# A change to a kernel

A Trainium2 kernel in raw Bass. Each change is traced through the code before it is run; then its result is given, and at the end why.

## The inputs

From the reference program:

~~~python
D_MODEL = 2048
BATCH = 1
SEQ = 256
DEPTH = 2
CHUNK = 64
N_MIXERS = 2
N_ATTN_LAYERS = (DEPTH + 1) // 2
N_SGU_LAYERS = DEPTH // 2
HEAD_DIM = 64
N_HEADS = D_MODEL // HEAD_DIM
N_KV_HEADS = 4
GROUP = N_HEADS // N_KV_HEADS
Q_WIDTH = N_HEADS * HEAD_DIM
KV_WIDTH = N_KV_HEADS * HEAD_DIM
QKV_WIDTH = Q_WIDTH + 2 * KV_WIDTH
WINDOW = 128
WINDOW_CHUNKS = WINDOW // CHUNK
BAND = WINDOW_CHUNKS * CHUNK
ROT_DIM = HEAD_DIM // 4
ROPE_THETA = 500000.0
NEG_INF = -1e30
SGU_BLOCK = 128
SGU_WIDTH = D_MODEL
SGU_GROUPS = 8
SGU_GROUP_DIM = SGU_WIDTH // SGU_GROUPS
D_FF = 4 * D_MODEL
NORM_EPS = 1e-6
POS_OFFSET_MAX = 65536
kernel_name = "hybrid_swa_sink_gmlp_trunk"
_drawn_inputs = setup_inputs
def setup_inputs(seed: int = 0) -> dict:
    key = jax.random.key(seed)
    ks = jax.random.split(key, 16)
    f32 = jnp.float32
    x = jax.random.normal(ks[0], (BATCH, SEQ, D_MODEL), f32)
    offsets = jax.random.randint(ks[1], (BATCH, 1), 0, POS_OFFSET_MAX, dtype=jnp.int32)
    positions = offsets + jnp.arange(SEQ, dtype=jnp.int32)[None, :]
    norm_gains = 1.0 + 0.05 * jax.random.normal(ks[2], (DEPTH, 4, D_MODEL), f32)
    attn_w_qkv = jax.random.normal(ks[3], (N_ATTN_LAYERS, D_MODEL, QKV_WIDTH), f32) * D_MODEL ** -0.5
    attn_w_o = jax.random.normal(ks[4], (N_ATTN_LAYERS, Q_WIDTH, D_MODEL), f32) * Q_WIDTH ** -0.5
    attn_sinks = jax.random.normal(ks[5], (N_ATTN_LAYERS, N_HEADS), f32)
    sgu_w_in = jax.random.normal(ks[6], (N_SGU_LAYERS, D_MODEL, 2 * SGU_WIDTH), f32) * D_MODEL ** -0.5
    sgu_ln_g = 1.0 + 0.05 * jax.random.normal(ks[7], (N_SGU_LAYERS, SGU_WIDTH), f32)
    sgu_ln_b = 0.02 * jax.random.normal(ks[8], (N_SGU_LAYERS, SGU_WIDTH), f32)
    sgu_w_s = jax.random.normal(ks[9], (N_SGU_LAYERS, SGU_GROUPS, SGU_BLOCK, SGU_BLOCK), f32) * SGU_BLOCK ** -0.5
    sgu_b_s = 0.1 * jax.random.normal(ks[10], (N_SGU_LAYERS, SGU_GROUPS, SGU_BLOCK), f32)
    sgu_w_out = jax.random.normal(ks[11], (N_SGU_LAYERS, SGU_WIDTH, D_MODEL), f32) * SGU_WIDTH ** -0.5
    mlp_w_up = jax.random.normal(ks[12], (DEPTH, D_MODEL, D_FF), f32) * D_MODEL ** -0.5
    mlp_w_down = jax.random.normal(ks[13], (DEPTH, D_FF, D_MODEL), f32) * D_FF ** -0.5
    return {"x": x, "positions": positions, "norm_gains": norm_gains,
            "attn_w_qkv": attn_w_qkv, "attn_w_o": attn_w_o, "attn_sinks": attn_sinks,
            "sgu_w_in": sgu_w_in, "sgu_ln_g": sgu_ln_g, "sgu_ln_b": sgu_ln_b,
            "sgu_w_s": sgu_w_s, "sgu_b_s": sgu_b_s, "sgu_w_out": sgu_w_out,
            "mlp_w_up": mlp_w_up, "mlp_w_down": mlp_w_down}
def setup_inputs(seed=0):
    import zlib
    import numpy as np
    out = dict(_drawn_inputs(seed))
    spreads = {}
    factors = {'attn_sinks': 6.809, 'sgu_ln_b': 5.769}
    for name, (base, spread) in spreads.items():
        noise = np.random.default_rng([zlib.crc32(name.encode()), seed]).standard_normal(out[name].shape)
        drawn = base * np.exp(spread * noise) if base else spread * noise
        out[name] = __import__('jax').numpy.asarray(drawn.astype(out[name].dtype))
    for name, factor in factors.items():
        out[name] = (out[name] * factor).astype(out[name].dtype)
    return out
~~~

## The kernel

This version passes the check below. Parts that the changes do not touch are left out, as marked.

~~~python
import math
from contextlib import ExitStack, contextmanager
import numpy as np
import concourse.bass as bass
from concourse import mybir
F32 = mybir.dt.float32
F32R = mybir.dt.float32r
I32 = mybir.dt.int32
ALU = mybir.AluOpType
ACT = mybir.ActivationFunctionType
AX_X = mybir.AxisListType.X
P = 128
SEQ = 256
TOK = SEQ // P
D = 2048
KB = D // P
COL = 512
NB = D // COL
SLAB_KB = 2
SLAB = SLAB_KB * COL
RAW_SLOTS = 4
SLOTS = 8
LEAD = 3
PAIRS = KB // SLAB_KB // 2
QUARTERS = 4
HEADS, HD, KVH = 32, 64, 4
GROUP = HEADS // KVH
PAIRED = GROUP // 2
CHUNK = 64
ROT = HD // 4
HALF = ROT // 2
THETA = 500000.0
SG = 8
# ... lines 34 to 40 stand in the diff
B_U, B_OUT = B_V + NB, B_V + 2 * NB
B_MLP1 = B_V + 3 * NB
BLOCKS = B_MLP1 + 2 * NB * QUARTERS
T_MLP0 = 2 * UNITS
T_V = T_MLP0 + 2 * NB * QUARTERS
T_U = T_V + UNITS
T_MLP1 = T_U + 2 * NB + UNITS
# ... lines 48 to 53 left out
class Chain:
    def __init__(self, eng, sem):
        self.eng, self.sem, self.n = eng, sem, 0
    def link(self, ins):
        self.n = self.n + 1
        ins.then_inc(self.sem, 1)
        self.eng.wait_ge(self.sem, self.n)
    @contextmanager
    def loop(self, start, end, links):
        before = self.n
# ... lines 64 to 67 left out
def trunk(nc, x, positions, gains, w_qkv, w_o, sinks, w_in, ln_g, ln_b, w_s, b_s, w_out, w_up, w_down, out):
    ctx = ExitStack()
    with ctx:
        def sb(name, shape, dt=F32):
            return ctx.enter_context(nc.sbuf_tensor(name, shape, dt))
# ... lines 73 to 78 left out
        a_hi = sb("a_hi", [P, KB, SEQ], F32R)
        a_lo = sb("a_lo", [P, KB, SEQ], F32R)
        b_hi = sb("b_hi", [P, KB, SEQ], F32R)
        b_lo = sb("b_lo", [P, KB, SEQ], F32R)
        w_raw = sb("w_raw", [P, RAW_SLOTS, SLAB])
        w_hi = sb("w_hi", [P, SLOTS, SLAB], F32R)
        w_lo = sb("w_lo", [P, SLOTS, SLAB], F32R)
        gain = sb("gain", [P, D])
        s = sb("s", [P, TOK, COL])
        work = sb("work", [P, 3072])
# ... lines 89 to 94 stand in the diff
        pre_ssq = sb("pre_ssq", [P, 2, TOK])
        sum_sq = sb("sum_sq", [P, TOK])
        mean_sq = sb("mean_sq", [P, TOK])
        root = sb("root", [P, TOK])
        r_in = sb("r_in", [P, TOK])
        r_out = sb("r_out", [P, TOK])
# ... lines 101 to 131 left out
        acc = [bank("acc0"), bank("acc1")]
        tb = [bank("t0"), bank("t1")]
# ... lines 134 to 137 left out
        x_landed = [sem(f"x_landed{i}") for i in range(NB)]
# ... lines 139 to 144 left out
        out_stored = sem("out_stored")
        consts_made = sem("consts_made")
        hi_made = sem("hi_made")
        lo_made = sem("lo_made")
        slab_used = sem("slab_used")
        half_done = sem("half_done")
        acc_free = sem("acc_free")
        t_filled = sem("t_filled")
        t_hi = sem("t_hi")
        t_lo = sem("t_lo")
        h_ready = sem("h_ready")
        squared = sem("squared")
        y_squared = sem("y_squared")
        y_scaled = sem("y_scaled")
        norm_sum = sem("norm_sum")
        norm_mean = sem("norm_mean")
        norm_root = sem("norm_root")
        norm_done = sem("norm_done")
# ... lines 163 to 187 left out
        out_ready = sem("out_ready")
        dve_chain = sem("dve_chain")
        block = ctx.enter_context(nc.Block())
        def at_least(eng, sem_, value):
            if not isinstance(value, int) or value > 0:
                eng.wait_ge(sem_, value)
        def product_done(eng, blk, t):
            if t == 0:
                eng.wait_ge(half_done, blk + 1)
            else:
                eng.wait_ge(slab_used, (blk + 1) * (2 * PAIRS))
# ... lines 199 to 203 left out
        def _(sp):
            def load_x(c):
                sp.dma_start(h[:, :, c * COL:(c + 1) * COL],
                             x[0].rearrange("(t p) n -> p t n", p=P)[:, :, c * COL:(c + 1) * COL]
                             ).then_inc(x_landed[c], 16)
# ... lines 209 to 234 left out
            with sp.Fori(0, NB) as j:
                load_block(j + B_V, w_in[0], j * COL + D)
            with sp.Fori(0, NB) as j:
                load_block(j + B_U, w_in[0], j * COL)
# ... lines 239 to 249 stand in the diff
            pool.wait_ge(consts_made, 1)
            nc.gpsimd.affine_select(out=ident[:, :], in_=ident[:, :], compare_op=ALU.not_equal, fill=1.0,
                                    base=0, pattern=[[-1, P]], channel_multiplier=1).then_inc(consts_made, 1)
# ... lines 253 to 255 left out
            def load_row(n, dst, row):
                pool.dma_start(dst, row.partition_broadcast(P)).then_inc(row_landed[n], 16)
            load_row(0, gain[:, :], gains[0, 1])
            pool.dma_start(bs_rows[:, :], b_s[0]).then_inc(ws_landed, 16)
            pool.wait_ge(y_scaled, 2 * NB)
# ... lines 261 to 263 left out
            pool.wait_ge(y_scaled, 4 * NB)
            load_row(2, gain[:, :], ln_g[0])
            pool.dma_start(ws_raw, w_s[0].rearrange("g i j -> i g j")).then_inc(ws_landed, 16)
            pool.wait_ge(normed, 2 * NB)
            load_row(4, gain[:, :], gains[1, 1])
            pool.wait_ge(y_scaled, 6 * NB)
# ... lines 270 to 328 stand in the diff
                for pair in range(PAIRS):
                    for half in range(TOK):
                        multiply(blk, x_hi, x_lo, pair, half)
# ... lines 332 to 369 left out
            def attend(g, in_o=False):
# ... lines 371 to 378 left out
                    hooks[2, 1] += [lambda: transpose_p(g, 1), lambda: weigh_v(g, 1),
                                    lambda: pe.wait_ge(o_lo, 2 * KVH)]
                else:
# ... lines 382 to 394 stand in the diff
                        plain_block(blk, a_hi, a_lo)
# ... lines 396 to 403 stand in the diff
                            pe.wait_ge(t_lo, q * (2 * NB) + (use0 + UNITS + 2 * NB))
                        for half in range(TOK):
                            multiply(blk, b_hi, b_lo, pair, half)
# ... lines 407 to 414 stand in the diff
            first_block(B_KV, 0, first_layer=True)
            def transpose_k(t):
                pe.wait_ge(rotated, 1)
# ... lines 418 to 421 left out
            plain_block(B_Q, a_hi, a_lo, {(0, 0): [lambda: transpose_k(0)], (0, 1): [lambda: transpose_k(1)]})
            pe.wait_ge(kt_copied, 2)
            with pe.Fori(0, KVH - 1) as g:
# ... lines 425 to 433 stand in the diff
            def transpose_ws():
                pe.wait_ge(ws_landed, 32)
                for g in range(SG):
# ... lines 437 to 439 left out
                nc.tensor.transpose(ob[0][:, 0:SG], bs_rows[:, :], ident[0:SG, 0:SG]).then_inc(small_filled, 1)
# ... lines 441 to 460 left out
                                                  (0, 1): [lambda: u_to_b(j - 1, 1)]})
            def gated_ready():
                pe.wait_ge(t_lo, T_U + 2 * NB)
# ... lines 464 to 472 stand in the diff
                for i in (2 * pair, 2 * pair + 1):
                    act.wait_ge(slab_landed[i % RAW_SLOTS],
                                blk * (32 * PAIRS // RAW_SLOTS) + 16 * (i // RAW_SLOTS + 1))
                    at_least(act, slab_used, blk * (2 * PAIRS) + (i + 1 - SLOTS))
                    nc.scalar.activation(w_hi[:, i % SLOTS, :], w_raw[:, i % RAW_SLOTS, :], ACT.Copy).then_inc(hi_made, 1)
# ... lines 478 to 534 stand in the diff
                return nc.scalar.activation(dst, acc[t][:, :], func, scale=r_in[:, t:t + 1])
            def square_y(blk, j, t, n):
                act.wait_ge(acc_free, blk * 2 + (t + 1))
                at_least(act, y_squared, j * TOK + (n + t))
                nc.scalar.activation(junk[:, :], y[:, t, bass.ds(j * COL, COL)], ACT.Square,
                                     accum_out=ssq[:, t, bass.ds(j, 1)]).then_inc(y_squared, 1)
            def product_to_y(base, j, n=None):
                for pair in range(PAIRS):
                    split_ahead(base + j, pair)
# ... lines 544 to 550 stand in the diff
                        n = q * (2 * NB) + j * 2 + (sq0 + t + 1)
                        read_out(blk, t, s[:, t, :], ACT.Relu).then_inc(acc_free, 1)
                        act.wait_ge(acc_free, blk * 2 + (t + 1))
# ... lines 554 to 557 left out
                def quarter(q, blk, first, last):
# ... lines 559 to 563 left out
                    if first:
                        act.wait_ge(norm_done, norms[0])
# ... lines 566 to 576 left out
                    if last:
                        for t in range(TOK):
                            square_y(blk + NB, 0, t, n)
# ... lines 580 to 586 stand in the diff
                quarter(0, base, True, False)
                with act.Fori(1, QUARTERS - 1) as q:
                    quarter(q, q * (2 * NB) + base, False, False)
# ... lines 590 to 598 left out
            nc.scalar.activation(gain_cols[:, :], sc[0][:, 0:P], ACT.Copy).then_inc(small_copied, 1)
            act.wait_ge(small_copied, 1)
            first_block(B_KV, 0, 0, layer0=True)
            act.wait_ge(norm_done, norms[0])
            for t in range(TOK):
                product_done(act, B_KV, t)
                once = acc[t][:, 0:256].rearrange("p (g d) -> p g d", g=KVH)
                nc.scalar.activation(k_sb[:, t, :].rearrange("p (g e d) -> p g e d", g=KVH, e=2),
                                     once.unsqueeze(2).to_broadcast([P, KVH, 2, HD]), ACT.Copy,
                                     scale=r_in[:, t:t + 1]).then_inc(qkv_evac, 1)
                nc.scalar.activation(v_band[:, 2 * t, :], acc[t][:, 256:512], ACT.Copy, scale=r_in[:, t:t + 1]
                                     ).then_inc(acc_free, 1)
            act.wait_ge(angles_made, 1)
            nc.scalar.activation(sincos[:, :, :, :], red[:, :, :, :], ACT.Sin).then_inc(sincos_made, 1)
            def q_evac(blk, t):
                read_out(blk, t, s[:, t, :], ACT.Copy).then_inc(acc_free, 1)
# ... lines 615 to 671 left out
            with act.Fori(0, KVH - 1) as g:
                attend(g + (B_Q + 1), g, True)
# ... lines 674 to 684 stand in the diff
                for t in range(TOK):
                    read_out(j + B_V, t, y[:, t, bass.ds(j * COL, COL)], ACT.Gelu_apprx_tanh).then_inc(acc_free, 1)
# ... lines 687 to 691 left out
            def u_evac(j):
                for t in range(TOK):
                    read_out(j + B_U, t, s[:, t, :], ACT.Gelu_apprx_tanh).then_inc(acc_free, 1)
# ... lines 695 to 697 left out
            for i in range(2):
                full = sc[i][:, :].rearrange("p (g n) -> p g n", g=4)
                nc.scalar.activation(wsT[0:CHUNK, 4 * i:4 * i + 4, :], full[0:CHUNK], ACT.Copy)
                nc.scalar.activation(wsT[CHUNK:P, 4 * i:4 * i + 4, CHUNK:P], full[CHUNK:P, :, CHUNK:P],
                                     ACT.Copy).then_inc(small_copied, 1)
            act.wait_ge(small_filled, 3)
            nc.scalar.activation(bs_cols[:, :], ob[0][:, 0:SG], ACT.Copy).then_inc(small_copied, 1)
# ... lines 705 to 716 left out
                split_s(t, 2 * (NB - 1) + T_U + t, 4 * (NB - 1))
            for pair in range(1, PAIRS):
# ... lines 719 to 729 stand in the diff
            link = chain.link
            norms, sums, squares, seen_h = [0], [0], [0], [0]
            def split_slabs(blk, pair):
                for i in (2 * pair, 2 * pair + 1):
                    dve.wait_ge(hi_made, blk * (2 * PAIRS) + (i + 1))
                    nc.vector.tensor_tensor(w_lo[:, i % SLOTS, :], w_raw[:, i % RAW_SLOTS, :],
                                            w_hi[:, i % SLOTS, :].bitcast(F32), ALU.subtract).then_inc(lo_made, 1)
# ... lines 737 to 806 stand in the diff
                nc.vector.tensor_tensor(dst, dst, gain[:, bass.ds(j * COL, COL)], ALU.mult).then_inc(y_scaled, 1)
            def product_to_y(blk0, j, add, n=None):
                for pair in range(PAIRS):
                    split_ahead(blk0 + j, pair)
                to_y(blk0 + j, j, add)
# ... lines 812 to 831 stand in the diff
                def quarter(q, blk, first, last):
                    if first:
                        first_block(blk, use0, 4 * layer + 2)
                    else:
                        for pair in range(PAIRS):
                            split_ahead(blk, pair)
                    with dve.Fori(1, NB) as j:
                        split_ahead(blk + j, 0)
                        up_splits(q, j - 1)
                        for pair in range(1, PAIRS):
                            split_ahead(blk + j, pair)
                    split_ahead(blk + NB, 0)
                    up_splits(q, NB - 1)
                    for pair in range(1, PAIRS):
                        split_ahead(blk + NB, pair)
                    to_y(blk + NB, 0, not first)
# ... lines 848 to 854 stand in the diff
                quarter(0, base, True, False)
                with dve.Fori(1, QUARTERS - 1) as q:
                    quarter(q, q * (2 * NB) + base, False, False)
                dve.wait_ge(row_landed[1 if layer == 0 else 5], 16)
                quarter(QUARTERS - 1, base + (QUARTERS - 1) * 2 * NB, False, True)
            def rotary_angles():
                dve.wait_ge(pos_landed, 16)
                dve.wait_ge(consts_made, 2 + HALF)
                link(nc.vector.tensor_copy(pos_f[:, :], pos_i[:, :]))
                for t in range(TOK):
                    last = nc.vector.tensor_scalar(ang[:, t, :], freq[:, :], pos_f[:, t:t + 1], None, ALU.mult)
                link(last)
                for i in range(2):
                    last = nc.vector.tensor_scalar(turns[:, i], ang[:, :, :], 1.0 / TWO_PI, 0.25 * i, ALU.mult, ALU.add)
                link(last)
                link(nc.vector.tensor_scalar(turns[:, :, :, :], turns[:, :, :, :], ROUNDER, None, ALU.add))
                link(nc.vector.tensor_scalar(turns[:, :, :, :], turns[:, :, :, :], ROUNDER, None, ALU.subtract))
                for n, part in enumerate((PI_1, PI_2, PI_3)):
                    for i in range(2):
                        last = nc.vector.scalar_tensor_tensor(
                            out=red[:, i], in0=turns[:, i], scalar=-part, in1=ang[:, :, :] if n == 0 else red[:, i],
                            op0=ALU.mult, op1=ALU.add)
                    link(last)
                link(nc.vector.tensor_scalar(red[:, 1], red[:, 1], math.pi / 2, None, ALU.add))
                nc.vector.tensor_scalar(red[:, :, :, :], red[:, :, :, :], PI_MAX, -PI_MAX, ALU.min, ALU.max
                                        ).then_inc(angles_made, 1)
                dve.wait_ge(sinks_landed, 32)
                link(nc.vector.tensor_scalar(neg_sink[:, :, :, :], sink_rows[:, :, :].rearrange("p (g a) e -> p g e a", a=2),
                                             -1.0, None, ALU.mult))
            dve.wait_ge(small_copied, 1)
            first_block(B_KV, 0, 0, layer0=True)
            def rotate(x, heads):
                t1, t2 = x[:, :, :, 0:HALF], x[:, :, :, HALF:ROT]
                sin, cos = (sincos[:, i].unsqueeze(2).to_broadcast([P, TOK, heads, HALF]) for i in range(2))
                part = [rot[:, i, :, 0:heads, :] for i in range(4)]
# ... lines 890 to 894 left out
                nc.vector.tensor_tensor(t2, part[2], part[3], ALU.add).then_inc(rotated, 1)
# ... lines 896 to 899 left out
            dve.wait_ge(acc_free, 2 * B_KV + 2)
# ... lines 901 to 904 left out
            def rotate_q(blk):
                dve.wait_ge(acc_free, blk * 2 + 2)
# ... lines 907 to 928 left out
            def normalise(g, half):
# ... lines 930 to 932 left out
                for i in range(2):
                    nk, _ = keys(2 * half + i)
                    p = probs[:, i, :].rearrange("p (m n) -> p m n", m=PAIRED)[:, :, 0:nk]
                    last = nc.vector.tensor_tensor(p, p, r_den[:, i, :].unsqueeze(2).to_broadcast([P, PAIRED, nk]),
                                                   ALU.mult)
                last.then_inc(probs_made, 1)
            def split_o(g, half):
                dve.wait_ge(o_hi, g * 2 + (half + 1))
                for i in range(2):
                    c = 2 * half + i
                    at = (slice(None), bass.ds(g * PAIRED, PAIRED), slice(c * CHUNK, (c + 1) * CHUNK))
                    last = nc.vector.tensor_tensor(b_lo[at], ob[i][:, 0:256].rearrange("p (h n) -> p h n", h=PAIRED),
# ... lines 945 to 968 left out
            attend(B_WO, KVH - 1, False)
            to_y(B_WO, 0, False)
# ... lines 971 to 978 stand in the diff
                    dve.wait_ge(acc_free, j * 2 + (2 * B_V + t + 1))
                    nc.vector.bn_stats(stats[:, t, bass.ds(j, 1), :].rearrange("p a n -> p (a n)"),
                                       y[:, t, bass.ds(j * COL, COL)]).then_inc(dve_chain, 1)
# ... lines 982 to 989 left out
                last = nc.vector.bn_aggr(moments[:, t, :], stats[:, t].rearrange("p j n -> p (j n)"))
            link(last)
# ... lines 992 to 998 stand in the diff
            def layer_norm(c):
                f = slice(c * COL, (c + 1) * COL)
# ... lines 1001 to 1004 left out
                for t in range(TOK):
                    last = nc.vector.tensor_tensor(y[:, t, f], y[:, t, f], gain[:, f], ALU.mult)
                link(last)
                for t in range(TOK):
                    nc.vector.tensor_tensor(y[:, t, f], y[:, t, f], lnb[:, f], ALU.add).then_inc(normed, 1)
# ... lines 1010 to 1017 left out
            def apply_gates(j):
                for t in range(TOK):
                    dve.wait_ge(acc_free, j * 2 + (2 * B_U + t + 1))
# ... lines 1021 to 1040 left out
            for pair in range(1, PAIRS):
                split_ahead(B_OUT, pair)
            to_y(B_OUT, 0, False)
# ... lines 1044 to 1058 stand in the diff
    import concourse.bacc as bacc
    from concourse.bass_utils import run_bass_kernel_spmd
    nc = bacc.Bacc("TRN2", target_bir_lowering=False, num_devices=1)
# ... lines 1062 to 1070 left out
~~~

## The check

Each version is built for the chip and then run in the instruction-level simulator with its race detector on. The run must end, and the outputs must be finite and agree with the reference within bounds. A version can fail by a data race, a semaphore race, a deadlock, NaN or inf, wrong values, a read of memory that it has not written, or a refusal by the build. The simulator fills memory that was never written with NaN and refuses most reads of bytes that still belong to an earlier tile.

## Change 1, to the kernel above

~~~diff
--- before.py
+++ after.py
@@ -34,7 +34,8 @@
 SGD = D // SG
 EPS = 1e-6
 SCALE = 1.0 / math.sqrt(HD)
-UNITS = D // 256
+UNIT = [(0, 0), (1, 0), (0, 1), (1, 1), (2, 0), (2, 1), (3, 0), (3, 1)]
+UNITS = len(UNIT)
 B_KV, B_Q, B_WO = 0, 1, 5
 B_MLP0 = B_WO + NB
 B_V = B_MLP0 + 2 * NB * QUARTERS
@@ -89,6 +90,7 @@
         ident = sb("ident", [P, P])
         gain_rows = sb("gain_rows", [P, P])
         gain_cols = sb("gain_cols", [P, 8 * KB])
+        warm = sb("warm", [P, 1])
         bs_rows = sb("bs_rows", [SG, P])
         bs_cols = sb("bs_cols", [P, SG])
         ssq = sb("ssq", [P, TOK, NB])
@@ -239,11 +241,12 @@
             with sp.Fori(0, NB) as j:
                 load_block(j + B_OUT, w_out[0], j * COL)
             load_mlp(B_MLP1, 1)
-            for c in range(NB):
-                sp.wait_ge(out_ready, c + 1)
-                sp.dma_start(out[0].rearrange("(t p) n -> p t n", p=P)[:, :, c * COL:(c + 1) * COL],
-                             h[:, :, c * COL:(c + 1) * COL]).then_inc(out_stored, 16)
-            sp.wait_ge(out_stored, 16 * NB)
+            for n in range(UNITS):
+                t, c = n // NB, n % NB
+                f = slice(c * COL, (c + 1) * COL)
+                sp.wait_ge(out_ready, n + 1)
+                sp.dma_start(out[0, t * P:(t + 1) * P, f], h[:, t, f]).then_inc(out_stored, 16)
+            sp.wait_ge(out_stored, 16 * UNITS)
         @block.gpsimd
         def _(pool):
             nc.gpsimd.memset(ident[:, :], 0.0).then_inc(consts_made, 1)
@@ -270,59 +273,65 @@
             load_row(5, gain[:, :], gains[1, 3])
         @block.tensor
         def _(pe):
-            def multiply(blk, x_hi, x_lo, pair, half):
-                if pair == 0:
-                    at_least(pe, acc_free, blk * 2 + (half - 1))
-                last = None
+            def multiply_slab(blk, x_hi, x_lo, i, t):
+                if i == 0:
+                    at_least(pe, acc_free, blk * 2 + (t - 1))
+                if t == 0:
+                    pe.wait_ge(lo_made, blk * (2 * PAIRS) + (i + 1))
+                for k in range(SLAB_KB):
+                    kb = i * SLAB_KB + k
+                    tok = slice(t * P, (t + 1) * P)
+                    col = slice(k * COL, (k + 1) * COL)
+                    w1, w2 = w_hi[:, i % SLOTS, col], w_lo[:, i % SLOTS, col]
+                    nc.tensor.matmul(acc[t][:, :], lhsT=x_hi[:, kb, tok], rhs=w1, start=(kb == 0), stop=False)
+                    nc.tensor.matmul(acc[t][:, :], lhsT=x_hi[:, kb, tok], rhs=w2, start=False, stop=False)
+                    last = nc.tensor.matmul(acc[t][:, :], lhsT=x_lo[:, kb, tok], rhs=w1,
+                                            start=False, stop=(kb == KB - 1))
+                if t == 1:
+                    last.then_inc(slab_used, 1)
+                elif i == 2 * PAIRS - 1:
+                    last.then_inc(half_done, 1)
+            def multiply(blk, x_hi, x_lo, pair, t):
                 for i in (2 * pair, 2 * pair + 1):
-                    if half == 0:
-                        pe.wait_ge(lo_made, blk * (2 * PAIRS) + (i + 1))
-                    for k in range(SLAB_KB):
-                        kb = i * SLAB_KB + k
-                        tok = slice(half * P, (half + 1) * P)
-                        col = slice(k * COL, (k + 1) * COL)
-                        w1, w2 = w_hi[:, i % SLOTS, col], w_lo[:, i % SLOTS, col]
-                        nc.tensor.matmul(acc[half][:, :], lhsT=x_hi[:, kb, tok], rhs=w1,
-                                         start=(kb == 0), stop=False)
-                        nc.tensor.matmul(acc[half][:, :], lhsT=x_hi[:, kb, tok], rhs=w2,
-                                         start=False, stop=False)
-                        last = nc.tensor.matmul(acc[half][:, :], lhsT=x_lo[:, kb, tok], rhs=w1,
-                                                start=False, stop=(kb == KB - 1))
-                    if half == 1 and i == 2 * pair:
-                        last.then_inc(slab_used, 1)
-                if half == 1:
-                    last.then_inc(slab_used, 1)
-                elif pair == PAIRS - 1:
-                    last.then_inc(half_done, 1)
+                    multiply_slab(blk, x_hi, x_lo, i, t)
             def transpose_s(t, use, ready, count):
                 pe.wait_ge(ready, count)
                 at_least(pe, t_lo, use - 1)
                 for k in range(4):
                     last = nc.tensor.transpose(tb[t][:, k * P:(k + 1) * P], s[:, t, k * P:(k + 1) * P], ident[:, :])
                 last.then_inc(t_filled, 1)
-            def transpose_unit(u, use0, first_layer=False):
+            def transpose_unit(n, use0, first_layer=False):
+                pair, t = UNIT[n]
                 if first_layer:
-                    if u % 2 == 0:
-                        pe.wait_ge(x_landed[u // 2], 16)
+                    pe.wait_ge(x_landed[pair], 16)
                 else:
-                    pe.wait_ge(h_ready, h_base[0] + u + 1)
-                at_least(pe, t_lo, use0 + u - 1)
-                for k in range(2):
+                    pe.wait_ge(h_ready, h_base[0] + n + 1)
+                at_least(pe, t_lo, use0 + n - 1)
+                for k in range(4):
+                    f = (4 * pair + k) * P
+                    last = nc.tensor.transpose(tb[n % 2][:, k * P:(k + 1) * P], h[:, t, f:f + P], ident[:, :])
+                last.then_inc(t_filled, 1)
+            def last_block(blk, use0=None):
+                for pair in (0, 1):
                     for t in range(TOK):
-                        at = (k * TOK + t) * P
-                        f = (2 * u + k) * P
-                        last = nc.tensor.transpose(tb[u % 2][:, at:at + P], h[:, t, f:f + P], ident[:, :])
-                last.then_inc(t_filled, 1)
+                        multiply(blk, b_hi, b_lo, pair, t)
+                for t in range(TOK):
+                    for i in range(4, 8):
+                        if t == 1 and i == 7 and use0 is not None:
+                            transpose_unit(0, use0)
+                        multiply_slab(blk, b_hi, b_lo, i, t)
             def first_block(blk, use0, first_layer=False):
-                transpose_unit(0, use0, first_layer)
-                transpose_unit(1, use0, first_layer)
-                for pair in range(PAIRS):
-                    pe.wait_ge(t_lo, use0 + 2 * pair + 2)
-                    multiply(blk, a_hi, a_lo, pair, 0)
-                    if pair < PAIRS - 1:
-                        transpose_unit(2 * pair + 2, use0, first_layer)
-                        transpose_unit(2 * pair + 3, use0, first_layer)
-                    multiply(blk, a_hi, a_lo, pair, 1)
+                if first_layer:
+                    transpose_unit(0, use0, True)
+                order = [(t, i) for t in range(TOK) for i in range(4)]
+                order += [(t, i) for pair in (2, 3) for t in range(TOK) for i in (2 * pair, 2 * pair + 1)]
+                units = {0: 1, 2: 2, 4: 3, 6: 4, 8: 5, 10: 6, 12: 7}
+                for step, (t, i) in enumerate(order):
+                    if i % 2 == 0:
+                        pe.wait_ge(t_lo, use0 + UNIT.index((i // 2, t)) + 1)
+                    multiply_slab(blk, a_hi, a_lo, i, t)
+                    if step in units:
+                        transpose_unit(units[step], use0, first_layer)
                 h_base[0] += 0 if first_layer else UNITS
             h_base = [0]
             def plain_block(blk, x_hi, x_lo, hooks=None):
@@ -382,13 +391,13 @@
                     hooks[3, 0] = [lambda: transpose_p(g, 1)]
                     hooks[3, 1] = [lambda: weigh_v(g, 1)]
                 return hooks
-            def mlp(base, layer, use0):
+            def mlp(base, layer, use0, then):
                 def up_to_b(q, j, t):
                     use = q * (2 * NB) + j * 2 + (use0 + UNITS + t)
                     transpose_s(t, use, squared, q * (2 * NB) + j * 2 + (2 * NB * QUARTERS * layer + t + 1))
                 def both(q, j):
                     return {(0, 0): [lambda: up_to_b(q, j, 0)], (0, 1): [lambda: up_to_b(q, j, 1)]}
-                def quarter(q, blk, first):
+                def quarter(q, blk, first, then=None, last=False):
                     if first:
                         first_block(blk, use0)
                     else:
@@ -396,8 +405,10 @@
                     with pe.Fori(1, NB) as j:
                         plain_block(blk + j, a_hi, a_lo, both(q, j - 1))
                     down(q, blk + NB, 0, both(q, NB - 1))
-                    with pe.Fori(1, NB) as j:
+                    with pe.Fori(1, NB - 1 if last else NB) as j:
                         down(q, blk + (NB + j), j, None)
+                    if last:
+                        last_block(blk + 2 * NB - 1, then)
                 def down(q, blk, j, hooks):
                     for pair in range(PAIRS):
                         if hooks and pair == PAIRS - 1:
@@ -407,8 +418,9 @@
                             for step in (hooks or {}).get((pair, half), ()):
                                 step()
                 quarter(0, base, True)
-                with pe.Fori(1, QUARTERS) as q:
+                with pe.Fori(1, QUARTERS - 1) as q:
                     quarter(q, q * (2 * NB) + base, False)
+                quarter(QUARTERS - 1, base + (QUARTERS - 1) * 2 * NB, False, then, True)
             pe.wait_ge(consts_made, 2)
             pe.wait_ge(gains_landed, 16)
             nc.tensor.transpose(sc[0][:, 0:P], gain_rows[:, :], ident[:, :]).then_inc(small_filled, 1)
@@ -425,9 +437,10 @@
                 plain_block(g + (B_Q + 1), a_hi, a_lo, attend(g))
             pe.wait_ge(o_lo, 2 * (KVH - 1))
             plain_block(B_WO, b_hi, b_lo, attend(KVH - 1, in_o=True))
-            with pe.Fori(1, NB) as j:
+            with pe.Fori(1, NB - 1) as j:
                 plain_block(j + B_WO, b_hi, b_lo)
-            mlp(B_MLP0, 0, UNITS)
+            last_block(B_WO + NB - 1, UNITS)
+            mlp(B_MLP0, 0, UNITS, T_V)
             first_block(B_V, T_V)
             with pe.Fori(1, NB) as j:
                 plain_block(j + B_V, a_hi, a_lo)
@@ -464,9 +477,10 @@
             plain_block(B_OUT, b_hi, b_lo, {(0, 0): [lambda: u_to_b(NB - 1, 0)],
                                             (0, 1): [lambda: u_to_b(NB - 1, 1)],
                                             (2, 1): [gated_ready]})
-            with pe.Fori(1, NB) as j:
+            with pe.Fori(1, NB - 1) as j:
                 plain_block(j + B_OUT, b_hi, b_lo)
-            mlp(B_MLP1, 1, T_MLP1 - UNITS)
+            last_block(B_OUT + NB - 1, T_MLP1 - UNITS)
+            mlp(B_MLP1, 1, T_MLP1 - UNITS, None)
         @block.scalar
         def _(act):
             def split_slabs(blk, pair):
@@ -478,57 +492,61 @@
             def split_ahead(blk, pair):
                 if not (isinstance(blk, int) and blk == BLOCKS - 1 and pair + LEAD >= PAIRS):
                     split_slabs(*after_pair(blk, pair))
-            def split_unit(u, use0, norm):
-                act.wait_ge(t_filled, use0 + u + 1)
-                for k in range(2):
-                    kb = 2 * u + k
-                    at = k * SEQ
-                    last = nc.scalar.activation(a_hi[:, kb, :], tb[u % 2][:, at:at + SEQ], ACT.Copy,
-                                                scale=gain_cols[:, norm * KB + kb:norm * KB + kb + 1])
+            def split_unit(n, use0, norm):
+                pair, t = UNIT[n]
+                act.wait_ge(t_filled, use0 + n + 1)
+                for k in range(4):
+                    kb = 4 * pair + k
+                    last = nc.scalar.activation(a_hi[:, kb, t * P:(t + 1) * P], tb[n % 2][:, k * P:(k + 1) * P],
+                                                ACT.Copy, scale=gain_cols[:, norm * KB + kb:norm * KB + kb + 1])
                 last.then_inc(t_hi, 1)
             def split_s(t, use, kb0):
                 act.wait_ge(t_filled, use + 1)
                 nc.scalar.activation(b_hi[:, bass.ds(kb0, 4), t * P:(t + 1) * P],
                                      tb[t][:, :].rearrange("p (k n) -> p k n", k=4), ACT.Copy).then_inc(t_hi, 1)
-            def take_root():
+            def take_root(tok=slice(0, TOK)):
                 norms[0] += 1
                 act.wait_ge(norm_mean, norms[0])
-                nc.scalar.activation(root[:, :], mean_sq[:, :], ACT.Sqrt).then_inc(norm_root, 1)
+                nc.scalar.activation(root[:, tok], mean_sq[:, tok], ACT.Sqrt).then_inc(norm_root, 1)
             norms = [0]
             def square_h(t, part):
                 f = slice(part * D // 2, (part + 1) * D // 2)
                 nc.scalar.activation(b_hi[:, 8 * part + 4 * t:8 * part + 4 * t + 4, :].rearrange("p k n -> p (k n)"),
                                      h[:, t, f], ACT.Square, accum_out=pre_ssq[:, part, t:t + 1]).then_inc(norm_sum, 1)
-            def h_updated(layer0, part):
+            def first_block(blk, use0, norm, layer0=False):
+                h0 = h_seen[0]
+                h_seen[0] += 0 if layer0 else UNITS
+                def square(t, part):
+                    if layer0:
+                        for c in (2 * part, 2 * part + 1):
+                            act.wait_ge(x_landed[c], 16)
+                    else:
+                        act.wait_ge(h_ready, h0 + UNIT.index((2 * part + 1, t)) + 1)
+                    square_h(t, part)
                 if layer0:
-                    for c in (2 * part, 2 * part + 1):
-                        act.wait_ge(x_landed[c], 16)
+                    split_unit(0, use0, norm)
+                    split_slabs(0, 0)
+                    split_unit(1, use0, norm)
+                    split_slabs(0, 1)
+                split_unit(2, use0, norm)
+                split_unit(3, use0, norm)
+                if layer0:
+                    split_slabs(0, 2)
                 else:
-                    h_seen[0] += UNITS // 2
-                    act.wait_ge(h_ready, h_seen[0])
-            def first_block(blk, use0, norm, layer0=False):
-                split_unit(0, use0, norm)
-                split_unit(1, use0, norm)
-                if layer0:
-                    split_slabs(0, 0)
-                for pair in range(PAIRS):
-                    if pair < PAIRS - 1:
-                        split_unit(2 * pair + 2, use0, norm)
-                        split_unit(2 * pair + 3, use0, norm)
-                    if layer0 and pair == 0:
-                        for ahead in range(1, LEAD):
-                            split_slabs(0, ahead)
-                    split_ahead(blk, pair)
-                    if pair == 1:
-                        h_updated(layer0, 0)
-                        square_h(0, 0)
-                    if pair == 2:
-                        square_h(1, 0)
-                        h_updated(layer0, 1)
-                        square_h(0, 1)
-                    if pair == 3:
-                        square_h(1, 1)
-                        take_root()
+                    split_ahead(blk - 1, 3)
+                split_ahead(blk, 0)
+                split_unit(4, use0, norm)
+                square(0, 0)
+                split_ahead(blk, 1)
+                split_unit(5, use0, norm)
+                square(1, 0)
+                split_unit(6, use0, norm)
+                split_ahead(blk, 2)
+                square(0, 1)
+                split_unit(7, use0, norm)
+                square(1, 1)
+                take_root()
+                split_ahead(blk, 3)
             h_seen = [0]
             def read_out(blk, t, dst, func):
                 product_done(act, blk, t)
@@ -544,7 +562,18 @@
                 if n is not None:
                     for t in range(TOK):
                         square_y(base + j, j, t, n)
-            def mlp(base, layer, use0, n):
+            def last_block(blk, n, then=None):
+                for pair in range(PAIRS - 1):
+                    split_ahead(blk, pair)
+                square_y(blk, NB - 1, 0, n)
+                take_root(slice(0, 1))
+                if then:
+                    split_unit(0, *then)
+                square_y(blk, NB - 1, 1, n)
+                take_root(slice(1, 2))
+                if then:
+                    split_unit(1, *then)
+            def mlp(base, layer, use0, n, then):
                 sq0 = 2 * NB * QUARTERS * layer
                 def up_evac(q, blk, j):
                     for t in range(TOK):
@@ -580,7 +609,7 @@
                     if last:
                         with act.Fori(1, NB - 1) as j:
                             product_to_y(blk + NB, j, n)
-                        product_to_y(blk + NB, NB - 1, n)
+                        last_block(blk + 2 * NB - 1, n, then)
                     else:
                         with act.Fori(1, NB) as j:
                             product_to_y(blk + NB, j)
@@ -674,11 +703,11 @@
             attend(B_WO, KVH - 1, False)
             for t in range(TOK):
                 square_y(B_WO, 0, t, 0)
-            with act.Fori(1, NB) as j:
+            nc.scalar.activation(warm[:, :], ident[:, 0:1], ACT.Sqrt)
+            with act.Fori(1, NB - 1) as j:
                 product_to_y(B_WO, j, 0)
-            take_root()
-            mlp(B_MLP0, 0, UNITS, 2 * NB)
-            take_root()
+            last_block(B_WO + NB - 1, 0, (UNITS, 2))
+            mlp(B_MLP0, 0, UNITS, 2 * NB, (T_V, 4))
             first_block(B_V, T_V, 4)
             act.wait_ge(norm_done, norms[0])
             def v_evac(j):
@@ -719,11 +748,11 @@
                 split_ahead(B_OUT, pair)
             for t in range(TOK):
                 square_y(B_OUT, 0, t, 4 * NB)
-            with act.Fori(1, NB) as j:
+            nc.scalar.activation(warm[:, :], ident[:, 0:1], ACT.Sqrt)
+            with act.Fori(1, NB - 1) as j:
                 product_to_y(B_OUT, j, 4 * NB)
-            take_root()
-            mlp(B_MLP1, 1, T_MLP1 - UNITS, 6 * NB)
-            take_root()
+            last_block(B_OUT + NB - 1, 4 * NB, (T_MLP1 - UNITS, 6))
+            mlp(B_MLP1, 1, T_MLP1 - UNITS, 6 * NB, None)
         @block.vector
         def _(dve):
             chain = Chain(dve, dve_chain)
@@ -737,70 +766,79 @@
             def split_ahead(blk, pair):
                 if not (isinstance(blk, int) and blk == BLOCKS - 1 and pair + LEAD >= PAIRS):
                     split_slabs(*after_pair(blk, pair))
-            def split_unit(u, use0, norm):
-                dve.wait_ge(t_hi, use0 + u + 1)
-                for k in range(2):
-                    kb = 2 * u + k
+            def split_unit(n, use0, norm):
+                pair, t = UNIT[n]
+                dve.wait_ge(t_hi, use0 + n + 1)
+                for k in range(4):
+                    kb = 4 * pair + k
+                    tok = slice(t * P, (t + 1) * P)
                     last = nc.vector.scalar_tensor_tensor(
-                        out=a_lo[:, kb, :], in0=tb[u % 2][:, k * SEQ:(k + 1) * SEQ],
+                        out=a_lo[:, kb, tok], in0=tb[n % 2][:, k * P:(k + 1) * P],
                         scalar=gain_cols[:, norm * KB + kb:norm * KB + kb + 1],
-                        in1=a_hi[:, kb, :].bitcast(F32), op0=ALU.mult, op1=ALU.subtract)
+                        in1=a_hi[:, kb, tok].bitcast(F32), op0=ALU.mult, op1=ALU.subtract)
                 last.then_inc(t_lo, 1)
             def split_s(t, use, kb0):
                 dve.wait_ge(t_hi, use + 1)
                 at = (slice(None), bass.ds(kb0, 4), slice(t * P, (t + 1) * P))
                 nc.vector.tensor_tensor(b_lo[at], tb[t][:, :].rearrange("p (k n) -> p k n", k=4),
                                         b_hi[at].bitcast(F32), ALU.subtract).then_inc(t_lo, 1)
-            def update_h(u):
-                f = slice(u * 256, (u + 1) * 256)
-                for t in range(TOK):
-                    last = nc.vector.scalar_tensor_tensor(out=h[:, t, f], in0=y[:, t, f], scalar=r_out[:, t:t + 1],
-                                                          in1=h[:, t, f], op0=ALU.mult, op1=ALU.add)
-                last.then_inc(h_ready, 1)
-            def mean(sum_):
+            def update_h(n, done=h_ready):
+                pair, t = UNIT[n]
+                f = slice(pair * COL, (pair + 1) * COL)
+                nc.vector.scalar_tensor_tensor(out=h[:, t, f], in0=y[:, t, f], scalar=r_out[:, t:t + 1],
+                                               in1=h[:, t, f], op0=ALU.mult, op1=ALU.add).then_inc(done, 1)
+            def mean(tok=slice(0, TOK)):
                 norms[0] += 1
-                nc.vector.tensor_scalar(mean_sq[:, :], sum_, 1.0 / D, EPS, ALU.mult, ALU.add).then_inc(norm_mean, 1)
-            def inverse(dst):
+                nc.vector.tensor_scalar(mean_sq[:, tok], sum_sq[:, tok], 1.0 / D, EPS, ALU.mult, ALU.add
+                                        ).then_inc(norm_mean, 1)
+            def inverse(dst, tok=slice(0, TOK)):
                 dve.wait_ge(norm_root, norms[0])
-                nc.vector.reciprocal(dst, root[:, :]).then_inc(norm_done, 1)
+                nc.vector.reciprocal(dst[:, tok], root[:, tok]).then_inc(norm_done, 1)
             def first_block(blk, use0, norm, layer0=False):
-                def update(u):
-                    if not layer0 and u < UNITS:
-                        update_h(u)
-                if not layer0:
-                    dve.wait_ge(norm_done, norms[0])
-                update(0)
-                update(1)
-                for u in range(2):
-                    update(u + 2)
-                    split_unit(u, use0, norm)
+                def update(n):
+                    if not layer0:
+                        update_h(n)
                 if layer0:
+                    split_unit(0, use0, norm)
                     split_slabs(0, 0)
-                for pair in range(PAIRS):
-                    if pair < PAIRS - 1:
-                        for u in (2 * pair + 2, 2 * pair + 3):
-                            update(u + 2)
-                            split_unit(u, use0, norm)
-                    if layer0 and pair == 0:
-                        for ahead in range(1, LEAD):
-                            split_slabs(0, ahead)
-                    split_ahead(blk, pair)
-                    if pair == 2 and layer0:
-                        rotary_angles()
-                    if pair == PAIRS - 1:
-                        sums[0] += 2 * TOK
-                        dve.wait_ge(norm_sum, sums[0])
-                        link(nc.vector.tensor_tensor(sum_sq[:, :], pre_ssq[:, 0, :], pre_ssq[:, 1, :], ALU.add))
-                        mean(sum_sq[:, :])
-                        inverse(r_in[:, :])
+                    split_unit(1, use0, norm)
+                    split_slabs(0, 1)
+                update(3)
+                split_unit(2, use0, norm)
+                split_unit(3, use0, norm)
+                if layer0:
+                    split_slabs(0, 2)
+                else:
+                    split_ahead(blk - 1, 3)
+                split_ahead(blk, 0)
+                update(4)
+                split_unit(4, use0, norm)
+                update(5)
+                split_ahead(blk, 1)
+                split_unit(5, use0, norm)
+                update(6)
+                update(7)
+                split_unit(6, use0, norm)
+                split_ahead(blk, 2)
+                split_unit(7, use0, norm)
+                if layer0:
+                    rotary_angles()
+                sums[0] += 2 * TOK
+                dve.wait_ge(norm_sum, sums[0])
+                link(nc.vector.tensor_tensor(sum_sq[:, :], pre_ssq[:, 0, :], pre_ssq[:, 1, :], ALU.add))
+                mean()
+                inverse(r_in)
+                split_ahead(blk, 3)
+            def tile_to_y(blk, j, add, t):
+                dst = y[:, t, bass.ds(j * COL, COL)]
+                product_done(dve, blk, t)
+                if add:
+                    nc.vector.tensor_tensor(dst, acc[t][:, :], dst, ALU.add).then_inc(acc_free, 1)
+                else:
+                    nc.vector.tensor_copy(dst, acc[t][:, :]).then_inc(acc_free, 1)
             def to_y(blk, j, add):
                 for t in range(TOK):
-                    dst = y[:, t, bass.ds(j * COL, COL)]
-                    product_done(dve, blk, t)
-                    if add:
-                        nc.vector.tensor_tensor(dst, acc[t][:, :], dst, ALU.add).then_inc(acc_free, 1)
-                    else:
-                        nc.vector.tensor_copy(dst, acc[t][:, :]).then_inc(acc_free, 1)
+                    tile_to_y(blk, j, add, t)
             def scale_y(j, t, n):
                 dst = y[:, t, bass.ds(j * COL, COL)]
                 dve.wait_ge(y_squared, j * TOK + (n + t + 1))
@@ -812,20 +850,34 @@
                 if n is not None:
                     for t in range(TOK):
                         scale_y(j, t, n)
-            def finish_y(blk0, add, n):
+            def finish_y(blk0, add, n, then=None):
                 with dve.Fori(1, NB - 1) as j:
                     product_to_y(blk0, j, add, n)
-                for pair in range(PAIRS):
-                    split_ahead(blk0 + NB - 1, pair)
-                to_y(blk0 + NB - 1, NB - 1, add)
-                scale_y(NB - 1, 0, n)
-                dve.wait_ge(y_squared, n + 2 * NB)
-                link(nc.vector.tensor_reduce(sum_sq[:, :], ssq[:, :, :], AX_X, ALU.add))
-                mean(sum_sq[:, :])
-                scale_y(NB - 1, 1, n)
-                inverse(r_out[:, :])
-                dve.wait_ge(y_scaled, n + 2 * NB)
-            def mlp(base, layer, use0, n):
+                blk = blk0 + NB - 1
+                for pair in range(PAIRS - 1):
+                    split_ahead(blk, pair)
+                for t in range(TOK):
+                    tok = slice(t, t + 1)
+                    if t == 1 and then:
+                        split_unit(0, *then)
+                    tile_to_y(blk, NB - 1, add, t)
+                    dve.wait_ge(y_squared, n + 2 * (NB - 1) + t + 1)
+                    link(nc.vector.tensor_reduce(sum_sq[:, tok], ssq[:, t, :], AX_X, ALU.add))
+                    mean(tok)
+                    scale_y(NB - 1, t, n)
+                    inverse(r_out, tok)
+                    dve.wait_ge(norm_done, norms[0])
+                    dve.wait_ge(y_scaled, n + 2 * (NB - 1) + t + 1)
+                    if not then:
+                        for pair in range(PAIRS):
+                            update_h(UNIT.index((pair, t)), out_ready)
+                    elif t == 0:
+                        update_h(0)
+                        update_h(1)
+                    else:
+                        update_h(2)
+                        split_unit(1, *then)
+            def mlp(base, layer, use0, n, then):
                 def up_splits(q, j):
                     for t in range(TOK):
                         split_s(t, q * (2 * NB) + j * 2 + (use0 + UNITS + t), j * 4)
@@ -848,7 +900,7 @@
                     if last:
                         for t in range(TOK):
                             scale_y(0, t, n)
-                        finish_y(blk + NB, True, n)
+                        finish_y(blk + NB, True, n, then)
                     else:
                         with dve.Fori(1, NB) as j:
                             product_to_y(blk + NB, j, not first)
@@ -971,8 +1023,8 @@
             dve.wait_ge(row_landed[0], 16)
             for t in range(TOK):
                 scale_y(0, t, 0)
-            finish_y(B_WO, False, 0)
-            mlp(B_MLP0, 0, UNITS, 2 * NB)
+            finish_y(B_WO, False, 0, (UNITS, 2))
+            mlp(B_MLP0, 0, UNITS, 2 * NB, (T_V, 4))
             first_block(B_V, T_V, 4)
             def v_stats(j):
                 for t in range(TOK):
@@ -992,7 +1044,7 @@
             norms[0] += 1
             nc.vector.tensor_scalar(mean_sq[:, :], moments[:, :, 1], EPS, None, ALU.add).then_inc(norm_mean, 1)
             split_ahead(B_U, 0)
-            inverse(r_out[:, :])
+            inverse(r_out)
             dve.wait_ge(norm_done, norms[0])
             dve.wait_ge(row_landed[2], 16)
             dve.wait_ge(row_landed[3], 16)
@@ -1044,15 +1096,8 @@
             dve.wait_ge(row_landed[4], 16)
             for t in range(TOK):
                 scale_y(0, t, 4 * NB)
-            finish_y(B_OUT, False, 4 * NB)
-            mlp(B_MLP1, 1, T_MLP1 - UNITS, 6 * NB)
-            dve.wait_ge(norm_done, norms[0])
-            for c in range(NB):
-                f = slice(c * COL, (c + 1) * COL)
-                for t in range(TOK):
-                    last = nc.vector.scalar_tensor_tensor(out=h[:, t, f], in0=y[:, t, f], scalar=r_out[:, t:t + 1],
-                                                          in1=h[:, t, f], op0=ALU.mult, op1=ALU.add)
-                last.then_inc(out_ready, 1)
+            finish_y(B_OUT, False, 4 * NB, (T_MLP1 - UNITS, 6))
+            mlp(B_MLP1, 1, T_MLP1 - UNITS, 6 * NB, None)
 INS = ("x", "positions", "norm_gains", "attn_w_qkv", "attn_w_o", "attn_sinks", "sgu_w_in", "sgu_ln_g", "sgu_ln_b",
        "sgu_w_s", "sgu_b_s", "sgu_w_out", "mlp_w_up", "mlp_w_down")
 def kernel(**inputs):
~~~

### Trace

1. Hunks in order.
   - `UNIT`: eight (pair, t) units.
   - `warm`: [P, 1] fp32.
   - SP: eight stores on `out_ready`/`out_stored`.
   - PE: `multiply_slab`, `transpose_unit`, `last_block` and `first_block` touch `acc`, `tb`, `half_done`, `slab_used`, `t_filled` and `h_ready`. `mlp` peels its last quarter.
   - ACT: `split_unit`, `take_root`, `first_block` and `last_block` touch `a_hi`, `b_hi`, `root`, `t_hi` and `norm_root`. There are two Sqrt calls on `warm`.
   - DVE: `split_unit`, `update_h`, `mean`, `inverse`, `first_block` and `finish_y` touch `a_lo`, `h`, `y`, `r_out` and `sum_sq`. The separate final output loop goes.

2. Unit geometry. Unit n covers kb 4·pair to 4·pair+3 for one token half. Four 128-column transposes fill one 2 KiB bank, `tb[n % 2]`. PE writes at `k * P`; ACT and DVE read the same offset into `a_hi[:, kb, tok]` and `a_lo[:, kb, tok]`. Slab i holds kb 2i and 2i+1, so `UNIT.index((i // 2, t))` is the right producer. All 16 kb by two halves are covered once.

3. Could PE reach a slab before its unit is transposed? Unit 0 comes earlier; units 1, 2, 3 follow steps 0, 2, 4 and units 4, 5, 6, 7 follow steps 6, 8, 10, 12.
   - Step 0 waits for `t_lo` use0+1, step 2 for +2, step 4 (t=1, i=0) for index 2 plus 1 = 3, and step 6 for +4.
   - Steps 8, 10, 12 and 14 need units 4, 5, 6 and 7.
   Each unit is issued before the step that needs it.

4. Does a bank get overwritten? Unit n waits for `t_lo` at use0+n-1, so use n-2, the former owner of that `tb`, has been split by DVE. `UNITS` stays 8, so `T_MLP0`, `T_V` and `T_MLP1` keep their values. MLP0 unit 0 has use 8 and waits for 7, which covers use 6 in `tb[0]`.

5. Weight slabs across the seam. With `LEAD` 3, `split_ahead(blk, 0)` makes (blk, 3), pair 1 makes (blk+1, 0), pair 2 makes (blk+1, 1) and pair 3 makes (blk+1, 2).
   - `last_block` and `finish_y` run pairs 0 to 2; the next `first_block` begins with `split_ahead(blk - 1, 3)` on ACT and DVE alike. No pair is lost or doubled.
   - Slabs 2 and 3 of blk+1 need `slab_used` up to blk·8+4. PE supplies that from pairs 0 and 1 before its long t=0 run.
   - At the very end, pair 0 still gives (31-style last block, 3) and the `BLOCKS - 1` guard drops the others.
   - Layer 0 calls (0,0), (0,1), (0,2), then `split_ahead(0, 0)` for pair 3: complete.

6. Does the transpose inside `last_block` make a cycle? PE order is t=0 slabs 4 to 7, t=1 slabs 4 to 6, unit 0, then slab 7.
   - The t=0 slab 7 raises `half_done` to blk+1. DVE copies `acc[0]`, ACT squares, DVE reduces and takes the mean, ACT takes the root, DVE inverts, and `update_h(0)` raises `h_ready`. None of these waits on t=1 slab 7.
   - PE then fills unit 0. ACT `split_unit(0)` raises `t_hi`; DVE `split_unit(0)` follows `update_h(1)`.
   - PE finishes slab 7, raising `slab_used` to (blk+1)·8, and DVE copies `acc[1]`.
   - ACT `split_unit(1)` needs PE's unit 1, after step 0 of the next block. Step 0 needs `t_lo` use0+1, `lo_made` blk·8+1 and `acc_free` blk·2-1, all available; unit 1 needs `h_ready` +2, already given.
   The chain runs through.

7. The rest of `first_block`. DVE gives updates 3, then 4, 5, 6, 7. Unit 3 needs `h_ready` +4, unit 4 needs +5, unit 5 needs +6 and units 6 and 7 need +7 and +8; each update stands before the DVE split that waits for that unit. `split_ahead(blk, 1)` needs `slab_used` blk·8+1 and +2, from steps 4 and 5. `split_ahead(blk, 2)` needs +3 and +4, from steps 6 and 7. `split_ahead(blk, 3)` needs +5 and +6, from steps 10 and 11. None depends on a later ACT or DVE item.

8. Squares. `square(t, part)` waits on the index of (2·part+1, t): 2, 4, 7 and 8. Count 2 covers (0,0) and (1,0); count 7 covers (2,0) and (3,0). These match the reads of `h[:, t, f]`. The output lands in `b_hi`, which `last_block` read. ACT has by then waited for `acc_free` of t=1, which DVE raises only after `slab_used` says PE finished. `norm_sum` still grows by 4.

9. Is the early `a_hi` write safe? Unit 0 writes kb 0 to 3 while the last block is running, but that block multiplies `b_hi` and `b_lo`. Its `t_filled` comes from PE after every older `a_hi` matmul. The Trainium skill's TensorE page says MATMULs start and complete in program order, so older reads are over.

10. Half-width norm state. Both engines now count two norms per last block: ACT through two `take_root` calls, DVE through two `mean` calls.
   - `mean_sq`, `root` and `r_out` use separate columns; the later full-width writes follow `norm_root` and `norm_done` waits.
   - `tensor_reduce` on `ssq[:, t, :]` waits for `y_squared` n+7 or n+8, and `link` holds `mean`.
   - The skill's VectorE page warns that a same-engine read of a fresh [P,1] scalar can be stale. Here `dve.wait_ge(norm_done, norms[0])` precedes each `update_h`, and the `y_scaled` wait at n+7 or n+8 covers the fresh `y`.

11. Does `y` or `r_out` change before late updates? Update 4 reads `r_out[:, 0:1]`, while the intervening `inverse` writes only column 1, then `r_in`. ACT writes `y` in B_V only after `h_ready` +8; DVE writes it in MLP after the `t_hi` of unit 7, which follows all updates. Closed.

12. Output. At t=0 updates go to units (0,0), (1,0), (2,0), (3,0), then the same for t=1. SP uses `t, c = n // NB, n % NB`: n=0, 3, 4, 7 store (0,0), (0,3), (1,0), (1,3). Thresholds 1 to 8 match, and `out_stored` ends at 128. Each DMA reads a finished tile disjoint from later DVE writes.

13. `warm` is written under its own name and never read. Its input `ident[:, 0:1]` is ready through `consts_made` to PE, `small_filled` and ACT. It holds 0 or 1, so Sqrt is finite. Later signalled and awaited ACT work separates its two writes. SBUF to SBUF Sqrt is legal on ScalarE.

14. Loop bounds. Each `Fori(1, NB - 1)` covers j=1, 2; `last_block` takes j=3 on PE and ACT, and `finish_y` on DVE. MLP's peeled q=3 matches the other engines' existing peel. `h_base` advances only after non-first-layer blocks, so the early unit 0 sees the proper base.

15. Forecast. The riskiest new access is PE's unit 0 read of `h` inside the still open last block; `h_ready` at `h_base[0] + 1`, raised after `norm_done` and `y_scaled`, closes it, and step 6 finds no cycle. Omitted lines, including the B_V root and the buffer overlays, are not decided here. No fault follows from the printed lines, so a pass is expected.

Verdict before the run: it passes the check (chance of passing: 88 in 100).

### Result

The version passed the check.

## Why change 1 passed

A near version deadlocked:

~~~text
DeadlockException: Deadlock detected!
simulate(): machine quiescent with 41 timeline(s) still parked — deadlock:
  core 0 I-1196: parked on SemWait { wait: SyncWait { sync_type: semaphore, id: 131, ant_name: Some("y_scaled"), wait_mode: sem_ge_imm, wait_value: Some(8), wait_reg: None }, receive_overhead_ns: 8 }
  core 0 I-1238: parked on SemWait { wait: SyncWait { sync_type: semaphore, id: 121, ant_name: Some("lo_made"), wait_mode: sem_ge_imm, wait_value: Some(3), wait_reg: None }, receive_overhead_ns: 29 }
[cut]
~~~

From that version to this one:

~~~diff
--- before.py
+++ after.py
@@ -528,8 +528,8 @@
                     split_slabs(0, 0)
                     split_unit(1, use0, norm)
+                    split_slabs(0, 1)
                 split_unit(2, use0, norm)
                 split_unit(3, use0, norm)
                 if layer0:
-                    split_slabs(0, 1)
                     split_slabs(0, 2)
                 else:
@@ -803,9 +803,9 @@
                     split_slabs(0, 0)
                     split_unit(1, use0, norm)
+                    split_slabs(0, 1)
                 update(3)
                 split_unit(2, use0, norm)
                 split_unit(3, use0, norm)
                 if layer0:
-                    split_slabs(0, 1)
                     split_slabs(0, 2)
                 else:
~~~

The place most open to a cycle is layer 0 of the new `first_block`. PE runs token half 0 over slabs 0 to 3 before half 1, and `units` puts `transpose_unit` 2 after step 2. Step 2 is slab 2, whose `pe.wait_ge(lo_made, blk * (2 * PAIRS) + (i + 1))` asks for 3 at block 0. Slab 2 belongs to pair 1, so ACT and DVE must split pair 1 before they wait for unit 2. The `split_slabs(0, 1)` placed after `split_unit(1, use0, norm)` and before `split_unit(2, use0, norm)` does that on both engines.

The near version called it after `split_unit(3, use0, norm)`. ACT then waited on `t_filled` for unit 2, DVE waited behind it, and PE waited on slab 2. The message shows `lo_made` at 3, exactly that wait. The `y_scaled` wait at 8 is likely Pool's `2 * NB`, downstream.

The rule comes from the code: what a PE step waits for must precede, in ACT's and DVE's order, any wait on a later PE step. Pair 2 is safe after unit 3, since slab 4 is first used at step 8. In later blocks, slabs 0 to 3 are split in the block before. A chip run is not run.

The trace in hindsight. Nothing tested the deciding point fully. Step 3 checked the transposes against `t_lo` but not `lo_made`. Step 5 counted layer 0's slabs, "(0,0), (0,1), (0,2)" then pair 3, and called them "complete"; the near version has the same count and deadlocks, so only the placement matters. Step 7 tested `slab_used`, not layer 0's split order.

Step 5 is false in "the next `first_block` begins with `split_ahead(blk - 1, 3)`": it follows `split_unit` 2 and 3. That is still early enough, as its slabs 4 and 5 are first needed at step 8.

Step 6 rightly clears the seam in `last_block`. Step 13's path to ACT through `small_filled` rests on a left-out line. The pass settles, for the simulator, the doubts of step 15 about left-out lines.

To carry over. When a change reorders matmul steps and interleaves transposes with them, walk the first block, where weights are not yet split ahead, in each engine's order. Check that every slab a step waits for is split before that engine waits on a transpose issued after the step; a count of slabs cannot show this.
